# A change to a kernel

A Trainium2 kernel in raw Bass. Each change is traced through the code before it is run; then its result is given, and at the end why.

## The inputs

From the reference program:

~~~python
D_MODEL = 1024
BATCH = 1
SEQ = 1024
DEPTH = 2
DEC_BATCH = 8
DEC_SEQ = 1
PAST_LEN = 4096
PAGE_SIZE = 128
N_A_LAYERS = DEPTH // 2
N_B_LAYERS = DEPTH - N_A_LAYERS
HG_HEAD_K = 128
HG_HEADS = D_MODEL // HG_HEAD_K
HG_HEAD_V = D_MODEL // HG_HEADS
HG_KEY_DIM = HG_HEADS * HG_HEAD_K
HG_VAL_DIM = HG_HEADS * HG_HEAD_V
HG_CHUNK = 64
ATT_HEAD_DIM = 64
ATT_Q_HEADS = D_MODEL // ATT_HEAD_DIM
ATT_KV_HEADS = max(1, ATT_Q_HEADS // 8)
ATT_GROUP = ATT_Q_HEADS // ATT_KV_HEADS
ATT_Q_DIM = ATT_Q_HEADS * ATT_HEAD_DIM
WINDOW = 128
ATT_BLOCK = WINDOW
ROPE_THETA = 500000.0
ROT_DIM = ATT_HEAD_DIM // 4
NORM_EPS = 1e-6
MASK_VALUE = -1e30
kernel_name = 'yoco_hgrn2_swa_sink_decode_step'
F32 = jnp.float32
_drawn_inputs = setup_inputs
def setup_inputs(seed: int = 0) -> dict:
    key = jax.random.key(seed)
    ks = jax.random.split(key, 20)
    D = D_MODEL
    w_rows = min(WINDOW, PAST_LEN)
    a_in = 2 * HG_KEY_DIM + 2 * HG_VAL_DIM
    b_in = 2 * ATT_Q_DIM
    kv_out = 2 * ATT_KV_HEADS * ATT_HEAD_DIM
    nrm = jax.random.normal
    return {
        'x_prompt': nrm(ks[0], (BATCH, SEQ, D), F32),
        'x_sample': nrm(ks[1], (DEC_BATCH, DEC_SEQ, D), F32),
        'state_hgrn': 0.5 * nrm(ks[2], (N_A_LAYERS, DEC_BATCH, HG_HEADS, HG_HEAD_K, HG_HEAD_V), F32),
        'cache_k_win': nrm(ks[3], (DEC_BATCH, w_rows, ATT_KV_HEADS, ATT_HEAD_DIM), F32),
        'cache_v_win': nrm(ks[4], (DEC_BATCH, w_rows, ATT_KV_HEADS, ATT_HEAD_DIM), F32),
        'a_norm': 1.0 + 0.05 * nrm(ks[5], (N_A_LAYERS, D), F32),
        'a_w_in': nrm(ks[6], (N_A_LAYERS, D, a_in), F32) * D ** -0.5,
        'a_lb_logits': nrm(ks[7], (N_A_LAYERS, HG_KEY_DIM), F32),
        'a_gnorm': 1.0 + 0.05 * nrm(ks[8], (N_A_LAYERS, HG_HEAD_V), F32),
        'a_w_out': nrm(ks[9], (N_A_LAYERS, HG_VAL_DIM, D), F32) * HG_VAL_DIM ** -0.5,
        'kv_norm': 1.0 + 0.05 * nrm(ks[10], (D,), F32),
        'w_kv': nrm(ks[11], (D, kv_out), F32) * D ** -0.5,
        'b_norm': 1.0 + 0.05 * nrm(ks[12], (N_B_LAYERS, D), F32),
        'b_w_in': nrm(ks[13], (N_B_LAYERS, D, b_in), F32) * D ** -0.5,
        'b_sinks': nrm(ks[14], (N_B_LAYERS, ATT_Q_HEADS), F32),
        'b_w_out': nrm(ks[15], (N_B_LAYERS, ATT_Q_DIM, D), F32) * ATT_Q_DIM ** -0.5,
        'final_norm': 1.0 + 0.05 * nrm(ks[16], (D,), F32),
    }
def setup_inputs(seed=0):
    import zlib
    import numpy as np
    out = dict(_drawn_inputs(seed))
    spreads = {}
    factors = {'b_norm': 8.0, 'b_sinks': 8.0}
    for name, (base, spread) in spreads.items():
        noise = np.random.default_rng([zlib.crc32(name.encode()), seed]).standard_normal(out[name].shape)
        drawn = base * np.exp(spread * noise) if base else spread * noise
        out[name] = __import__('jax').numpy.asarray(drawn.astype(out[name].dtype))
    for name, factor in factors.items():
        out[name] = (out[name] * factor).astype(out[name].dtype)
    return out
~~~

## The kernel

This version passes the check below. Parts that the changes do not touch are left out, as marked.

~~~python
from contextlib import ExitStack
import concourse.bass as bass
from concourse import mybir
D = 1024
P = 128
KT = D // P
SEQ, DEC = 1024, 8
T = SEQ + DEC
NU = 3
TU = T // NU
TQ = T // 4
HEADS = 8
NC = SEQ // P
LEVELS = (1, 2, 4, 8, 16, 32, 64)
NL = len(LEVELS)
PIECES = ((1, 0), (2, 1), (2, 0), (3, 2), (3, 0), (3, 1))
# ... lines 17 to 30 left out
HK = KT // 2
NQ = 4 * NC
# ... lines 33 to 58 left out
        for m in range(HEADS - 1):
            slots[m + 1].append(("N", m, "act"))
    if it == HEADS + 1:
        slots[2].append(("N", HEADS - 1, "act"))
    return [g for s in slots for g in s]
GROUPS = [g for it in range(HEADS + 2) for g in turn_groups(it)]
GINDEX = {(name, r): i for i, (name, r, _) in enumerate(GROUPS)}
READ_COUNT = {}
for _who in ("act", "dve"):
    _n = 0
    for _g in GROUPS:
        if _g[2] == _who:
            _n += {"D": 2, "P": 3}.get(_g[0][0], 1)
            READ_COUNT[_g[0], _g[1]] = _n
NBANK_R = 5
def unit_bank(u):
    if u < 2 * NU:
        return u
    if u // NU == N_KV + 1:
        return (4, 5, 3)[u % NU]
    return u % (2 if NU * N_B2 <= u < NU * (N_BO + KT) else 3)
BEFORE = [max([v for v in range(u) if unit_bank(v) == unit_bank(u)], default=-1) for u in range(NU * NBLK)]
def gates_fill(s):
    return (36, 60, 90)[s + 3] if s < 0 else min(360, 90 + 270 * (s + 1) // 16)
def output_fill(s):
# ... lines 84 to 89 stand in the diff
def end_step(n):
    g = NU * (n - N_B2) + 2
    return -4 if g < 0 else GATE_END[g]
def half_step(h):
    if h < 6:
        return end_step(N_B2 + 2 + h // 2) + 1
    return h + 12 if h < KT else OUT_END[2 * KT + h - KT] + 1
def build(nc, ctx, ins, outs):
    fp32, fp32r, bf16, u8 = mybir.dt.float32, mybir.dt.float32r, mybir.dt.bfloat16, mybir.dt.uint8
    ALU, ACT = mybir.AluOpType, mybir.ActivationFunctionType
    AX = mybir.AxisListType
    x_d, w_d, gain_d, lbl_d, st_d, lmask_d, imask_d, ident_d, cs_d, amask_d, smask_d, sink_d, sinks_d, kc_d, vc_d, xt_d, xs_d = ins
    y_d, stp_d, sts_d, kwin_d, vwin_d = outs
    h1_d = nc.dram_tensor("h1_spill", [P, KT, T], fp32, kind="Internal").ap()
    vs_d = nc.dram_tensor("sample_values", [HEADS, P, DEC], fp32, kind="Internal").ap()
    rn_d = nc.dram_tensor("head_scales", [HEADS, 4, TQ], fp32, kind="Internal").ap()
    os_d = nc.dram_tensor("sample_outputs", [HEADS, DEC, P], fp32, kind="Internal").ap()
    sg_d = nc.dram_tensor("gate_spill", [P, HP, T], fp32, kind="Internal").ap()
    base = (nc.sbuf_base + 31) // 32 * 32
    at = [base]
    size = {fp32: 4, fp32r: 4, bf16: 2, u8: 1}
    def sb(name, shape, dt, cursor=at):
        n = size[dt]
        for s in shape[1:]:
            n *= s
# ... lines 115 to 119 left out
    XH, XL = sb("XH", [P, KT, T], fp32r), sb("XL", [P, KT, T], fp32r)
    AR = sb("AR", [P, KT, T], fp32r, [at[0]])
    A = sb("A", [P, KT, T], fp32)
# ... lines 123 to 168 left out
    VP = sb("VP", [P, NC, P], fp32, [rb_[0]])
    rb_[0] += 2 * 4 * NC * 192
    WXH, WXL = sb("WXH", [P, 2, HK, P], fp32r, [rb_[0]]), sb("WXL", [P, 2, HK, P], fp32r, [rb_[0] + 4 * T])
# ... lines 172 to 202 left out
    G = [ctx.enter_context(nc.psum_tensor(f"G{i}", [P, 512], fp32)) for i in range(3)]
    R = [ctx.enter_context(nc.psum_tensor(f"R{i}", [P, 512], fp32)) for i in range(NBANK_R)]
    U = [*G, *R[2:5]]
    RP = (R[3], R[4], R[0])
    def sem(name):
        return ctx.enter_context(nc.semaphore(name))
# ... lines 209 to 293 left out
    cache_in = sem("cache_in")
    d_qs = sem("d_qs")
    d_scores = sem("d_scores")
    d_copied = sem("d_copied")
    d_turned = sem("d_turned")
    d_max = sem("d_max")
    d_exp = sem("d_exp")
    d_prob = sem("d_prob")
    d_ptur = sem("d_ptur")
    d_pcop = sem("d_pcop")
    d_out = sem("d_out")
    d_done = sem("d_done")
    d_gated = sem("d_gated")
    sgd_in = sem("sgd_in")
    dve_small = sem("dve_small")
    gate_soft = sem("gate_soft")
    gate_log = sem("gate_log")
    gate_sig = sem("gate_sig")
    gate_silu = sem("gate_silu")
    sg_out = [sem(f"sg_out{i}") for i in range(NU)]
    sg_in = [sem(f"sg_in{i}") for i in range(2)]
    sc_done = sem("sc_done")
    sc_read = sem("sc_read")
    m_ready = sem("m_ready")
    p_exp = sem("p_exp")
# ... lines 319 to 324 stand in the diff
    gated = sem("gated")
    raw_half = [sem(f"raw_half{i}") for i in range(6)]
    sq2_done = sem("sq2_done")
    sq2_added = sem("sq2_added")
    rb2_done = sem("rb2_done")
    tile_hi = sem("tile_hi")
    tile_lo = sem("tile_lo")
    slice_hi = sem("slice_hi")
    slice_lo = sem("slice_lo")
    dec_hi = sem("dec_hi")
    dec_lo = sem("dec_lo")
    y_done = sem("y_done")
    y_pool = sem("y_pool")
    y_gain = sem("y_gain")
    y_out = sem("y_out")
    h1_out = (h1_out0, h1_out1)
    x_in = [ctx.enter_context(nc.semaphore(f"x_in{k}")) for k in range(KT)]
    raw_in = (raw_in0, raw_in1, raw_in2)
    def lower(ap, h):
        return ap.rearrange("p (n two h) -> p n two h", two=2, h=h)[:, :, 0, :]
    def upper(ap, h):
        return ap.rearrange("p (n two h) -> p n two h", two=2, h=h)[:, :, 1, :]
    def seg(i):
        return slice(i * TU, (i + 1) * TU)
    def half(i):
        return slice(i * 512, (i + 1) * 512)
# ... lines 351 to 357 left out
    def bank(r, name):
        return R[GINDEX[name, r] % NBANK_R]
# ... lines 360 to 364 left out
        at = SEQ - (SEQ >> (l - 1))
        return FP[:, at + odd:at + (SEQ >> l):2]
    def diagonals(r):
        return A[:, r, 0:32 * NC].rearrange("p (c w) -> p c w", c=NC)
    def split_tile(r, l):
        if l == 1 or r == HEADS - 1:
            return QM[:]
        at = 32 * NC
        return A[:, r:r + 2, :].rearrange("p m t -> p (m t)")[:, at:at + 32 * PW].rearrange("p (b w) -> p b w", w=PW)
# ... lines 374 to 382 left out
        at = SEQ - (SEQ >> (l - 1))
# ... lines 384 to 386 left out
    def query(q):
        return divmod(q, NC)
# ... lines 389 to 392 left out
    def half_tile(t, extra, h):
        at = SLOT[h % KT]
        return t[:, at // 2, HK * (at % 2):HK * (at % 2) + HK] if at < 6 else extra[:, at - 6]
    def raw_tile(h):
        at = SLOT[h % 6]
        return WR[:, at // 2, HK * (at % 2):HK * (at % 2) + HK]
    def res_tile(u):
        return RES[u % 6 // 3][:, seg(u % 3)]
    def pair(t, q):
        p, nb = query(q)
        return t[:, 2 * p:2 * p + 2, nb * P:(nb + 1) * P]
    def turned(kb):
        return PT[:].rearrange("p u (b j v w) -> p b j v u w", b=2, j=2, v=2)[:, kb]
    def two_banks(q):
        return q >= Q_TWO and q % NC != 0
    block = ctx.enter_context(nc.Block())
    @block.sync
    def _(sp):
# ... lines 411 to 414 left out
        def load_half(h):
            sp.wait_ge(*lo_value(N_B2 + 2 + h // 2 if h < 6 else N_BO + h - 6))
            ks = slice(0, HK) if h < KT else slice(HK, KT)
            sp.dma_start(raw_tile(h), w_d[N_BO + h % KT][:, ks]).then_inc(raw_half[h % 6], 16)
        sp.dma_start(WR[:, 0, 0:2], w_d[0][:, 0:2]).then_inc(first_in[0], 16)
        for k in range(KT):
            sp.dma_start(A[:, k, :], x_d[:, k, :]).then_inc(x_in[k], 16)
# ... lines 422 to 455 left out
        def sample_outputs(p):
# ... lines 457 to 460 left out
            sp.dma_start(A[:, p, SEQ:T], os_d[p].rearrange("n e -> e n"), allow_slow_non_contiguous=True).then_inc(os_in, 16)
# ... lines 462 to 530 left out
        def store_gate(g):
            j, i = divmod(g, NU)
            sp.wait_ge(gate_silu, g + 1)
            sp.dma_start(sg_d[:, j, seg(i)], EV2[:, seg(i)]).then_inc(sg_out[i], 16)
# ... lines 535 to 549 left out
        def second_residual(u):
            i, m = divmod(u, KT)
            if u == 0:
                sp.wait_ge(d_done, 1)
                sp.wait_ge(h1_out0, 16 * HK)
                sp.wait_ge(h1_out1, 16 * HK)
            if u >= 6:
                sp.wait_ge(unit_read, out_unit(0, 0, 0) + u - 5)
            sp.dma_start(res_tile(u), h1_d[:, m, seg(i)]).then_inc(x_in[u % 6], 16)
        def store_output(i, m):
            sp.wait_ge(y_done, KT * i + m + 1)
            sp.dma_start(y_d[:, m, seg(i)], H1[:, m, seg(i)]).then_inc(y_out, 16)
        for s in range(-3, NQ + 1):
            if 0 <= s + 1 < NQ:
# ... lines 564 to 567 left out
            for h in range(6, 2 * KT):
                if half_step(h - 6) + 1 == s and s < NQ:
# ... lines 570 to 573 left out
            if s == 12:
                sp.dma_start(SGD[:, 0:HK], sg_d[:, 0:HK, SEQ:T]).then_inc(sgd_in, 16)
# ... lines 576 to 578 left out
            if s == 20:
                stored_gates(HP - 1)
                sp.dma_start(SGD[:, HK:HP], sg_d[:, HK:HP, SEQ:T]).then_inc(sgd_in, 16)
# ... lines 582 to 584 left out
        for h in range(6, 2 * KT):
            if half_step(h - 6) + 1 >= NQ:
# ... lines 587 to 593 left out
    def _(pool):
# ... lines 595 to 599 left out
        def rest_part(n):
            pool.wait_ge(hi_done, n + 1)
            nc.gpsimd.tensor_tensor(WL[:, n % 3], WR[:, n % 3], WH[:, n % 3].bitcast(fp32), ALU.subtract
# ... lines 603 to 620 left out
        def update_k(r, l):
# ... lines 622 to 625 left out
            elif l in (1, 3, 6) and copied(r):
                pool.wait_ge(k_copied, 3 * r + (1, 3, 6).index(l) + 1)
# ... lines 628 to 683 left out
        def gate_product(g):
            i = g % NU
            pool.wait_ge(gate_sig, g + 1)
            nc.gpsimd.tensor_tensor(EV2[:, seg(i)], EV2[:, seg(i)], EV[:, seg(i)], ALU.mult).then_inc(gate_silu, 1)
        def normalise(q):
            keys = slice(P if q % NC == 0 else 0, 2 * P)
# ... lines 690 to 705 left out
        def cut_slice(q):
            pool.wait_ge(slice_hi, q - 15)
            nc.gpsimd.tensor_tensor(pair(AR, q), pair(A, q), pair(XL, q).bitcast(fp32), ALU.subtract
                                    ).then_inc(slice_lo, 1)
        for s in range(-3, NQ + 1):
            if 0 <= s + 1 < NQ:
# ... lines 712 to 720 left out
        for i in range(NU):
            for m in range(KT if i < NU - 1 else KT - 1):
                u = KT * i + m
                pool.wait_ge(sq2_done, u + 1)
                if m == 0:
                    ins = nc.gpsimd.tensor_copy(SQA[:, seg(i)], SQ[:, u % 2])
                else:
                    pool.wait_ge(sq2_added, u)
                    ins = nc.gpsimd.tensor_tensor(SQA[:, seg(i)], SQA[:, seg(i)], SQ[:, u % 2], ALU.add)
                ins.then_inc(sq2_added, 1)
        pool.wait_ge(rb2_done, NU + 1)
        for m in range(6, KT):
            pool.wait_ge(y_gain, m - 5)
            nc.gpsimd.tensor_tensor(H1[:, m, seg(2)], H1[:, m, seg(2)], RB[:, seg(2)], ALU.mult).then_inc(y_pool, 1)
    @block.scalar
    def _(act):
# ... lines 737 to 810 left out
        def spread_diagonal(r):
            act.wait_ge(read_dve, READ_COUNT["P3", r])
            for v in range(4):
                rows = slice(32 * v, 32 * v + 32)
                ins = nc.scalar.activation(AT[rows, :, rows], diagonals(r)[rows], ACT.Copy)
            ins.then_inc(at_spread, 1)
        def copy_head(p):
            for name, cols in (("O0", half(0)), ("O1", half(1))):
                act.wait_ge(group_done, group_value(p, name))
                nc.scalar.activation(A[:, p, cols], bank(p, name)[:], ACT.Copy).then_inc(read_act, 1)
# ... lines 821 to 824 left out
        def square_head(m):
# ... lines 826 to 831 left out
            nc.scalar.activation(SQN[:], A[:, m, :], ACT.Square).then_inc(sqn_done, 1)
# ... lines 833 to 849 left out
        for k in range(KT):
            act.wait_ge(x_in[k], 16)
            nc.scalar.activation(XH[:, k, :], A[:, k, :], ACT.Copy, scale=gain[:, GAIN_A, k:k + 1]).then_inc(x_hi_act, 1)
# ... lines 853 to 875 left out
        for i in range(2):
            act.wait_ge(spread, i + 1)
            nc.scalar.activation(RB[:, half(i)], R[i][:], ACT.Copy).then_inc(rb_done, 1)
        act.wait_ge(spread, 3)
        nc.scalar.activation(RB[:, SEQ:T], R[0][:, 0:DEC], ACT.Copy).then_inc(rb_done, 1)
# ... lines 881 to 911 left out
        def cut_output(k):
            act.wait_ge(g_done, k + 1)
            nc.scalar.activation(GR[:, GAT[k], :], A[:, k, :], ACT.Copy).then_inc(cut_hi, 1)
# ... lines 915 to 940 left out
        def rms(turn):
            act.wait_ge(sums_done, turn)
            for i in range(NU):
                ins = nc.scalar.activation(RB[:, seg(i)], R[i][:, 0:TU], ACT.Ln, scale=1.0 / D, bias=eps[:])
            ins.then_inc(ln_done, 1)
            act.wait_ge(ln_done, turn)
            nc.scalar.activation(RB[:], RB[:], ACT.Exp, scale=-0.5).then_inc(rb1_done, 1)
        for m in range(KT):
            prepare(N_AO + m + 2)
            act.wait_ge(unit_read, NU * (N_AO + m) + 3)
            nc.scalar.activation(XL[:, m, :], H1[:, m, :], ACT.Copy).then_inc(cut_hi, 1)
# ... lines 952 to 957 left out
        for i in range(2):
            act.wait_ge(v_turned, i + 1)
            nc.scalar.activation(VP[:, 4 * i:4 * i + 4], R[3 + i][:].rearrange("p (c w) -> p c w", c=4), ACT.Copy
                                 ).then_inc(vp_done, 1)
        def gate_softplus(n, i):
# ... lines 963 to 966 left out
            chained(nc.scalar.activation(EV2[:, seg(i)], EV[:, seg(i)], ACT.Abs))
            chained(nc.scalar.activation(EV2[:, seg(i)], EV2[:, seg(i)], ACT.Exp, scale=-1.0))
            nc.scalar.activation(EV2[:, seg(i)], EV2[:, seg(i)], ACT.Ln, bias=1.0).then_inc(gate_soft, 1)
        def gate_exponential(g):
            act.wait_ge(gate_log, g + 1)
            nc.scalar.activation(EV2[:, seg(g % NU)], EV2[:, seg(g % NU)], ACT.Exp).then_inc(gate_sig, 1)
# ... lines 973 to 978 left out
        for j in range(HP):
            for i in range(NU):
# ... lines 981 to 985 left out
                nc.scalar.activation(KE[:, seg(i)], G[i][:, 0:TU], ACT.Copy).then_inc(q_raw, 1)
        def exponentials(q):
            keys = slice(P if q % NC == 0 else 0, 2 * P)
# ... lines 989 to 992 left out
                                     scale=-1.0, accum_out=sm[:, 2, i:i + 1])
            act.wait_ge(m_ready, q + 1)
            nc.scalar.activation(sm[:, 3, :], sm[:, 1, :], ACT.Exp).then_inc(p_exp, 1)
        def copy_early(q):
            keys = slice(256 if q % NC == 0 else 0, 512)
            act.wait_ge(pt_done, q + 1)
            if q:
                act.wait_ge(pv_done, q)
            nc.scalar.activation(PT[:, 0, keys], R[2][:, keys], ACT.Copy).then_inc(pt_early, 1)
        def cut_slice(q):
            act.wait_ge(gated, q + 1)
            act.wait_ge(unit_done, NU * N_BO)
            nc.scalar.activation(pair(XL, q), pair(A, q), ACT.Copy).then_inc(slice_hi, 1)
        for s in range(-3, NQ + 1):
            if 0 <= s < NQ:
                copy_early(s)
            if s >= 17:
                cut_slice(s - 1)
            for n in range(N_B2 + 2, N_BO):
                if end_step(n - 3) + 1 == s:
                    prepare(n)
            for h in range(2 * KT):
                if half_step(h) == s:
                    prepare_half(h)
            if s == 5:
# ... lines 1018 to 1025 stand in the diff
                nc.scalar.activation(XL[:, 0:HK, seg(i)], A[:, 0:HK, seg(i)], ACT.Copy).then_inc(tile_hi, 1)
            if s == 22:
                act.wait_ge(d_gated, 2)
                nc.scalar.activation(XL[:, HK:HP, SEQ:T], A[:, HK:HP, SEQ:T], ACT.Copy).then_inc(dec_hi, 1)
            for g in range(NU * (HP - BG_FIRST)):
                if GATE_END[g] + 2 == s:
                    gate_exponential(NU * BG_FIRST + g)
            for g in range(NU * (HP - BG_FIRST)):
                if GATE_END[g] + 1 == s:
                    gate_softplus(N_B2 + g // NU, g % NU)
            if 0 <= s + 2 < NQ:
                exponentials(s + 2)
        for h in range(KT, 2 * KT):
            if half_step(h) > NQ:
                prepare_half(h)
        def rms_segment(i):
            act.wait_ge(sums_done, i + 2)
            nc.scalar.activation(RB[:, seg(i)], R[i][:, 0:TU], ACT.Ln, scale=1.0 / D, bias=eps[:]).then_inc(ln_done, 1)
            act.wait_ge(ln_done, i + 2)
            act.wait_ge(gated, NQ)
            nc.scalar.activation(RP[i][:, 0:TU], RB[:, seg(i)], ACT.Exp, scale=-0.5).then_inc(rb2_done, 1)
            if i == NU - 1:
                act.wait_ge(rb2_done, NU)
                nc.scalar.activation(RB[:, seg(i)], RB[:, seg(i)], ACT.Exp, scale=-0.5).then_inc(rb2_done, 1)
        for i in range(NU):
            for m in range(KT):
# ... lines 1052 to 1055 left out
                nc.scalar.activation(SQ[:, u % 2], H1[:, m, seg(i)], ACT.Square).then_inc(sq2_done, 1)
                if i == 2 and m >= 6:
                    act.wait_ge(sq2_done, u + 1)
                    nc.scalar.activation(H1[:, m, seg(i)], H1[:, m, seg(i)], ACT.Copy, scale=gain[:, GAIN_F, m:m + 1]
# ... lines 1060 to 1063 left out
        for m in range(6, KT):
            act.wait_ge(y_pool, m - 5)
            act.dma_start(y_d[:, m, seg(2)], H1[:, m, seg(2)]).then_inc(y_out, 16)
    @block.vector
    def _(dve):
        def rest_part(n):
            dve.wait_ge(hi_done, n + 1)
            nc.vector.tensor_tensor(WL[:, n % 3], WR[:, n % 3], WH[:, n % 3].bitcast(fp32), ALU.subtract
                                    ).then_inc(lo_dve, 1)
        def prepare_half(h):
            dve.wait_ge(hi_done, N_BO + h + 1)
            nc.vector.tensor_tensor(half_tile(WL, WXL, h), raw_tile(h), half_tile(WH, WXH, h).bitcast(fp32), ALU.subtract
                                    ).then_inc(lo_dve, 1)
        def evacuate(u, i, dst):
            dve.wait_ge(unit_done, u + 1)
            nc.vector.tensor_tensor(dst[:, seg(i)], U[unit_bank(u)][:, 0:TU], RB[:, seg(i)], ALU.mult).then_inc(unit_read, 1)
# ... lines 1080 to 1090 left out
        def merge_pair(r, l):
# ... lines 1092 to 1095 left out
            to = quarters(A[:, r, 0:32 * NC], l)
# ... lines 1097 to 1100 left out
        def copy_level(r, l):
# ... lines 1102 to 1107 left out
            for first in range(0, P, 2 * h):
                for odd in range(2):
                    rows = slice(first + h * odd, first + h * odd + h)
                    ins = nc.vector.tensor_copy(at[first:first + h, :, odd, first + h:first + 2 * h],
                                                data[rows, :, odd, first // 2:first // 2 + h])
# ... lines 1113 to 1192 left out
        def apply_norm(m):
            dve.wait_ge(rn_in, 16 * (m + 1))
            nc.vector.scalar_tensor_tensor(A[:, m, :], A[:, m, :], gain[:, GAIN_O, m:m + 1], RN[:], ALU.mult, ALU.mult
                                           ).then_inc(norm_done, 1)
        def apply_gate(m):
# ... lines 1198 to 1201 left out
            nc.vector.tensor_tensor(A[:, m, :], A[:, m, :], SG[m % 2][:], ALU.mult).then_inc(g_done, 1)
        nc.vector.memset(ones[:], 1.0).then_inc(setup_dve, 1)
        for b in R:
# ... lines 1205 to 1208 left out
        for k in range(KT):
            g = gain[:, GAIN_A, k:k + 1]
            dve.wait_ge(x_hi_act, k + 1)
            nc.vector.scalar_tensor_tensor(XL[:, k, :], A[:, k, :], g, XH[:, k, :].bitcast(fp32), ALU.mult, ALU.subtract
                                           ).then_inc(x_lo, 1)
        dve.wait_ge(lbl_in, 16)
        nc.vector.tensor_tensor(lbw[:, 1], lbw[:, 0], lbw[:, 0], ALU.subtract).then_inc(setup_dve, 1)
        for i in range(NU):
            dve.wait_ge(unit_done, i + 1)
            nc.vector.tensor_copy(RAWF[:, seg(i)], U[unit_bank(i)][:, 0:TU]).then_inc(unit_read, 1)
# ... lines 1219 to 1229 left out
        nc.vector.tensor_tensor(lb2[:, :, 0], lbw[:, 3], lbw[:, 3], ALU.subtract).then_inc(lb_done, 1)
# ... lines 1231 to 1297 left out
        def cut_output(k):
            dve.wait_ge(cut_hi, k + 1)
            nc.vector.tensor_tensor(AR[:, k, :], A[:, k, :], GR[:, GAT[k], :].bitcast(fp32), ALU.subtract).then_inc(cut_lo, 1)
# ... lines 1301 to 1328 left out
        def add_residual(m, i):
# ... lines 1330 to 1332 left out
            nc.vector.tensor_tensor(H1[:, m, seg(i)], G[i][:, 0:TU], RESO[m % 2][:, seg(i)], ALU.add
                                    ).then_inc(unit_read, 1)
        def cut_stream(m):
# ... lines 1336 to 1338 left out
            nc.vector.tensor_tensor(XH[:, m, :], H1[:, m, :], XL[:, m, :].bitcast(fp32), ALU.subtract
# ... lines 1340 to 1350 left out
        for b in R[0:2]:
# ... lines 1352 to 1369 left out
        def gate_raw2(n, i):
# ... lines 1371 to 1375 left out
            nc.vector.tensor_tensor(EV[:, seg(i)], G[unit_bank(u)][:, 0:TU], RB[:, seg(i)], ALU.mult
                                    ).then_inc(unit_read, 1)
        def gate_minimum(g):
            i = g % NU
            dve.wait_ge(gate_soft, g + 1)
            nc.vector.scalar_tensor_tensor(EV2[:, seg(i)], EV[:, seg(i)], 0.0, EV2[:, seg(i)], ALU.min, ALU.subtract
                                           ).then_inc(gate_log, 1)
        for j in range(BG_FIRST):
            for i in range(NU):
# ... lines 1385 to 1387 left out
                if j == 0 and i == 0:
                    dve.wait_ge(v_turned, 3)
                    nc.vector.tensor_copy(VN[:], R[2][0:DEC, 0:P]).then_inc(vn_done, 1)
# ... lines 1391 to 1395 left out
        for j in range(HP):
            for i in range(NU):
# ... lines 1398 to 1400 left out
                nc.vector.tensor_tensor(A[:, j, seg(i)], G[i][:, 0:TU], CS[:, 0, seg(i)], ALU.mult).then_inc(unit_read, 1)
# ... lines 1402 to 1408 left out
            nc.vector.tensor_tensor(A[:, j, :], A[:, j, :], KE2[:], ALU.add).then_inc(q_rot, 1)
        dve.wait_ge(q_rot, HP)
        def minima(q):
            keys = slice(P if q % NC == 0 else 0, 2 * P)
            sm = small[:, q % 2]
            h = 4 * (q // NC)
            if q >= 2:
                dve.wait_ge(pt_done, q - 1)
            for jj in range(2):
                dve.wait_ge(sc_done, 2 * q + 2)
                for v in range(2):
                    i = 2 * jj + v
                    ps = R[v][:, 2 * P * jj:2 * P * (jj + 1)]
                    ins = nc.vector.tensor_tensor_reduce(
                        out=SP_[q % 2][:, i, keys], in0=ps[:, keys], in1=amask[:, keys], scale=1.0,
                        scalar=sink[:, h + i:h + i + 1], op0=ALU.add, op1=ALU.min, accum_out=sm[:, 0, i:i + 1])
                ins.then_inc(sc_read, 1)
            dve.wait_ge(sc_read, 2 * q + 2)
            nc.vector.tensor_tensor(sm[:, 1, :], sm[:, 0, :], sink[:, h:h + 4], ALU.subtract).then_inc(m_ready, 1)
# ... lines 1428 to 1432 left out
        def copy_late(q):
            keys = slice(256 if q % NC == 0 else 0, 512)
            dve.wait_ge(pt_done, q + 1)
            if q:
                dve.wait_ge(pv_done, q)
            nc.vector.tensor_copy(PT[:, 1, keys], R[3][:, keys]).then_inc(pt_late, 1)
        def gate_output(q):
            dve.wait_ge(pv_done, q + 1)
            dve.wait_ge(sg_in[q % 2], 16 * (q // 2 + 1))
            if two_banks(q):
                for u in range(2):
                    part = slice(64 * u, 64 * u + 64)
                    ins = nc.vector.tensor_tensor(pair(A, q)[:, :, part], (R[4], G[2])[u][:, 0:P].rearrange(
                        "p (j w) -> p j w", j=2), SGR[:, q % 2, :, part], ALU.mult)
                ins.then_inc(gated, 1)
                return
            nc.vector.tensor_tensor(pair(A, q), R[4][:, 0:2 * P].rearrange("p (j w) -> p j w", j=2), SGR[:, q % 2],
                                    ALU.mult).then_inc(gated, 1)
        def first_half(t):
            u = out_unit(0, 0, 0) + t
            i, m = divmod(t, KT)
            dve.wait_ge(unit_done, u + 1)
            dve.wait_ge(x_in[t % 6], 16 * (t // 6 + 2))
            nc.vector.tensor_tensor(H1[:, m, seg(i)], G[unit_bank(u)][:, 0:TU], res_tile(t), ALU.add
                                    ).then_inc(unit_read, 1)
        def second_half(i, m):
            u = out_unit(1, i, m)
            dve.wait_ge(unit_done, u + 1)
            nc.vector.tensor_tensor(H1[:, m, seg(i)], G[unit_bank(u)][:, 0:TU], H1[:, m, seg(i)], ALU.add
                                    ).then_inc(unit_read, 1)
        def outputs(i, m):
            dve.wait_ge(rb2_done, i + 1)
            nc.vector.scalar_tensor_tensor(H1[:, m, seg(i)], H1[:, m, seg(i)], gain[:, GAIN_F, m:m + 1], RP[i][:, 0:TU],
                                           ALU.mult, ALU.mult).then_inc(y_done, 1)
        def sample_gates(a, b, turn):
            dve.wait_ge(sgd_in, 16 * turn)
            dve.wait_ge(d_done, 1)
            nc.vector.tensor_tensor(A[:, a:b, SEQ:T], A[:, a:b, SEQ:T], SGD[:, a:b], ALU.mult).then_inc(d_gated, 1)
        for s in range(-3, NQ + 1):
            if 0 <= s + 1 < NQ:
# ... lines 1473 to 1482 stand in the diff
            for g in range(NU * (HP - BG_FIRST)):
                if GATE_END[g] + 1 == s:
                    gate_minimum(NU * BG_FIRST + g)
            for n in range(N_B2 + 2, N_BO):
                if end_step(n - 3) + 1 == s:
                    prepare(n)
            for h in range(2 * KT):
                if half_step(h) == s:
                    prepare_half(h)
            for t in range(NU * KT):
                if OUT_END[t] == s:
                    first_half(t)
            if s == -3:
                chained(nc.vector.memset(QS[:], 0.0))
                nc.vector.tensor_copy(QS[0:64, :, 0, :], A[0:64, :, SEQ:T].rearrange("p j b -> p b j"))
                nc.vector.tensor_copy(QS[64:P, :, 1, :], A[64:P, :, SEQ:T].rearrange("p j b -> p b j")
                                      ).then_inc(d_qs, 1)
            if s == 2:
                dve.wait_ge(d_scores, 1)
                nc.vector.tensor_copy(SST[:], G[2][:, 0:P])
                nc.vector.tensor_tensor(SSN[:, P:], G[2][:, P:P + DEC], smask[:], ALU.add).then_inc(d_copied, 1)
            if s == 4:
                dve.wait_ge(d_turned, 1)
                chained(nc.vector.tensor_copy(SSN[:, 0:P], G[2][:, 2 * P:3 * P]))
                chained(nc.vector.reduce_max(dsm[:, 0:1], SSN[:], AX.X))
                chained(nc.vector.tensor_tensor(dsm[:, 0:1], dsm[:, 0:1], sinks[:], ALU.max))
                chained(nc.vector.tensor_scalar(dsm[:, 1:2], dsm[:, 0:1], -1.0, None, ALU.mult))
                nc.vector.tensor_tensor(dsm[:, 2:3], dsm[:, 1:2], sinks[:], ALU.add).then_inc(d_max, 1)
            if s == 6:
                dve.wait_ge(d_exp, 1)
                chained(nc.vector.tensor_tensor(dsm[:, 3:4], dsm[:, 3:4], dsm[:, 4:5], ALU.add))
                chained(nc.vector.reciprocal(dsm[:, 4:5], dsm[:, 3:4]))
                nc.vector.tensor_scalar(SSN[:], SSN[:], dsm[:, 4:5], None, ALU.mult).then_inc(d_prob, 1)
            if s == 8:
                dve.wait_ge(d_ptur, 1)
                nc.vector.tensor_copy(PST[:], G[2][:, 0:P])
                nc.vector.tensor_copy(PSN[:], G[2][0:DEC, P:2 * P]).then_inc(d_pcop, 1)
            if s == 10:
                dve.wait_ge(d_out, 1)
                res = G[2][:, 2 * P:3 * P].rearrange("p (b v j) -> p b v j", b=DEC, v=2)
                nc.vector.tensor_copy(A[0:64, :, SEQ:T].rearrange("p j b -> p b j"), res[0:64, :, 0, :])
                nc.vector.tensor_copy(A[64:P, :, SEQ:T].rearrange("p j b -> p b j"), res[64:P, :, 1, :]
# ... lines 1525 to 1535 stand in the diff
                dve.wait_ge(dec_hi, 1)
                nc.vector.tensor_tensor(AR[:, HK:HP, SEQ:T], A[:, HK:HP, SEQ:T], XL[:, HK:HP, SEQ:T].bitcast(fp32),
                                        ALU.subtract).then_inc(dec_lo, 1)
        for h in range(KT, 2 * KT):
            if half_step(h) > NQ:
                prepare_half(h)
        for i in range(NU):
            for m in range(KT):
                second_half(i, m)
                if i and m >= 3:
                    outputs(i - 1, m - 3)
            if i:
                for m in range(KT - 3, KT):
                    outputs(i - 1, m)
        for m in range(6):
            outputs(2, m)
    @block.tensor
    def _(pe):
        def streams(n, k):
            if n < N_AO:
                return XH[:, k, :], XL[:, k, :]
            if n < N_KV:
                return GR[:, GAT[k], :], AR[:, k, :]
            return XL[:, k, :], XH[:, k, :]
        def start_unit(n, i):
# ... lines 1561 to 1568 left out
        def product(n, i, k, p):
            xh, xl = streams(n, k)
            w, x = ((WH, xh), (WH, xl), (WL, xh))[p]
            return nc.tensor.matmul(U[unit_bank(NU * n + i)][:, 0:TU], w[:, n % 3, k, :], x[:, seg(i)],
# ... lines 1573 to 1601 left out
        def transposed(r, name, src):
            b = [open_group(r, f"{name}{i}") for i in range(2)]
            for c in range(NC):
                for i in range(2):
                    rows = slice(64 * i, 64 * i + 64)
                    ins = nc.tensor.transpose(b[i][:, 64 * c:64 * c + 64], src[rows, c * P:(c + 1) * P], ident[rows, rows])
# ... lines 1608 to 1690 left out
        def spread_scale():
            pe.wait_ge(rstd_done, 1)
            pe.wait_ge(masks_in, 16 * 3)
            for c in range(NC):
                ins = nc.tensor.matmul(R[c // 4][:, (c % 4) * P:(c % 4 + 1) * P], RSTD[:, c:c + 1].broadcast_to([P, P]),
# ... lines 1696 to 1699 left out
            nc.tensor.matmul(R[0][:, 0:DEC], RSTD[0:DEC, NC:NC + 1].broadcast_to([DEC, P]), ident[0:DEC, 0:DEC],
                             start=True, stop=True).then_inc(spread, 1)
        pe.wait_ge(setup_dve, 1)
        for _ in range(WARM):
            nc.tensor.matmul(G[2][:, 0:P], ones[:], ones[:], start=True, stop=True)
# ... lines 1705 to 1770 left out
        def chase(n, ready, done, sums=None):
# ... lines 1772 to 1782 left out
        def stream_sums():
            pe.wait_ge(sq1_added, KT)
            for i in range(NU):
                ins = nc.tensor.matmul(R[i][:, 0:TU], ones[:], SQA1[:, seg(i)], start=True, stop=True)
# ... lines 1787 to 1794 left out
        for i in range(2):
            for c in range(4):
                ins = nc.tensor.transpose(R[3 + i][:, c * P:(c + 1) * P], RES[0][:, (4 * i + c) * P:(4 * i + c + 1) * P],
# ... lines 1798 to 1800 left out
        nc.tensor.transpose(R[2][0:DEC, 0:P], RES[0][:, SEQ:T], ident[:]).then_inc(v_turned, 1)
# ... lines 1802 to 1805 left out
        def scores(q):
            p, nb = query(q)
            keys = slice(P if nb == 0 else 0, 2 * P)
            tok = slice((nb - 1) * P + keys.start, (nb + 1) * P)
            if q:
                pe.wait_ge(sc_read, 2 * q)
            else:
                pe.wait_ge(q_rot, HP)
                pe.wait_ge(kb_done, 1)
            for jj in range(2):
                for v in range(2):
                    rows = slice(64 * v, 64 * v + 64)
                    if nb == 0:
                        ins = nc.tensor.matmul(R[v][:, 2 * P * jj + P:2 * P * (jj + 1)], pair(A, q)[rows, jj],
                                               KNEG[rows, tok], start=True, stop=True)
                        continue
                    for u in range(0, P, 64):
                        ins = nc.tensor.matmul(R[v][u:u + 64, 2 * P * jj + u:2 * P * jj + u + 192],
                                               pair(A, q)[rows, jj, u:u + 64],
                                               KNEG[rows, tok.start + u:tok.start + u + 192], start=True, stop=True)
                ins.then_inc(sc_done, 1)
        def turn(q):
            pe.wait_ge(p_done, q + 1)
            if q:
                pe.wait_ge(pt_early, q)
                pe.wait_ge(pt_late, q)
            for kb in key_blocks(q):
                for i in range(4):
                    for u in range(2):
                        rows, cols = slice(64 * u, 64 * u + 64), slice(256 * kb + 64 * i, 256 * kb + 64 * i + 64)
# ... lines 1836 to 1841 stand in the diff
            pe.wait_ge(pt_late, q + 1)
            if q:
                pe.wait_ge(gated, q)
            blocks = key_blocks(q)
# ... lines 1846 to 1863 stand in the diff
                    rows = slice(64 * v, 64 * v + 64)
                    ins = nc.tensor.matmul(R[4][rows, 0:2 * P].rearrange("p (j u w) -> p j u w", j=2, u=2),
                                           VP[:, nb - 1 + kb, rows], turned(kb)[:, :, v], start=(kb == blocks[0]), stop=(kb == 1))
            ins.then_inc(pv_done, 1)
        def gates_part(a, b):
            for t in range(a, b):
                g, w = divmod(t, 24)
                n, i = N_B2 + g // NU, g % NU
                if w == 0:
                    start_unit(n, i)
                ins = product(n, i, w // 3, w % 3)
                if w == 23:
                    ins.then_inc(unit_done, 1)
        def output_product(f, i, m, w):
            u, h = out_unit(f, i, m), KT * f + m
            k, p = divmod(w, 3)
            if w == 0:
                pe.wait_ge(*lo_value(N_BO + h))
                pe.wait_ge(unit_read, BEFORE[u] + 1)
            wh, wl = half_tile(WH, WXH, h), half_tile(WL, WXL, h)
            xh, xl = XL[:, HK * f + k, seg(i)], AR[:, HK * f + k, seg(i)]
            wt, x = ((wh, xh), (wh, xl), (wl, xh))[p]
            return nc.tensor.matmul(G[unit_bank(u)][:, 0:TU], wt[:, k, :], x, start=(w == 0), stop=(w == 11))
        def output_part(a, b):
            for t in range(a, b):
                g, w = divmod(t, 12)
                i, m = divmod(g, KT)
                if m == 0 and w == 0:
                    pe.wait_ge(tile_lo, i + 1)
                ins = output_product(0, i, m, w)
                if w == 11:
                    ins.then_inc(unit_done, 1)
        def segment_sums(i):
            last = i == NU - 1
            pe.wait_ge(sq2_added, KT * (i + 1) - last)
            ins = nc.tensor.matmul(R[i][:, 0:TU], ones[:], SQA[:, seg(i)], start=True, stop=not last)
            if last:
                pe.wait_ge(sq2_done, KT * (i + 1))
                ins = nc.tensor.matmul(R[i][:, 0:TU], ones[:], SQ[:, (KT * i + KT - 1) % 2], start=False, stop=True)
            ins.then_inc(sums_done, 1)
# ... lines 1904 to 1915 stand in the diff
                output_part(output_fill(s - 1), output_fill(s))
            if s == 1:
                pe.wait_ge(d_qs, 1)
                pe.wait_ge(cache_in, 32)
                pe.wait_ge(unit_read, NU * N_B2)
                for b in range(DEC):
                    nc.tensor.matmul(G[2][:, 16 * b:16 * b + 16], RES[0][:, b * P:(b + 1) * P],
                                     QS[:, b].rearrange("p v j -> p (v j)"), start=True, stop=True)
                nc.tensor.matmul(G[2][:, P:P + DEC], QS[:].rearrange("p b v j -> p (b v j)"), KSN[:], start=True,
                                 stop=True).then_inc(d_scores, 1)
            if s == 3:
                pe.wait_ge(d_copied, 1)
                pe.wait_ge(vn_done, 1)
                nc.tensor.transpose(G[2][:, 2 * P:3 * P], SST[:], ident[:]).then_inc(d_turned, 1)
            if s == 7:
                pe.wait_ge(d_prob, 1)
                nc.tensor.transpose(G[2][:, 0:P], SSN[:, 0:P], ident[:])
                nc.tensor.transpose(G[2][0:DEC, P:2 * P], SSN[:, P:], ident[:]).then_inc(d_ptur, 1)
            if s == 9:
                pe.wait_ge(d_pcop, 1)
                nc.tensor.matmul(G[2][:, 2 * P:3 * P], VN[:], PSN[:], start=True, stop=False)
                for b in range(DEC):
                    cols = slice(2 * P + 16 * b, 2 * P + 16 * b + 16)
                    pc = slice(16 * b, 16 * b + 16)
                    ins = nc.tensor.matmul(G[2][:, cols], RES[1][:, b * P:(b + 1) * P], PST[:, pc], start=False,
# ... lines 1941 to 1946 stand in the diff
            for m in range(KT):
                if i == 0 and m == 2:
                    pe.wait_ge(gated, NQ)
                for w in range(12):
                    ins = output_product(1, i, m, w)
                ins.then_inc(unit_done, 1)
                if i and m == 2:
                    segment_sums(i - 1)
        segment_sums(2)
def kernel(**inputs):
    import numpy as np
    from concourse import bacc
    from concourse.bass_utils import run_bass_kernel_spmd
    f = np.float32
    v = {k: np.asarray(a) for k, a in inputs.items()}
    def features_first(a):
        return a.reshape(KT, P, -1).transpose(1, 0, 2)
    x = np.concatenate([v["x_prompt"][0], v["x_sample"][:, 0]], 0).T
    pair = np.arange(16).reshape(2, HP).T.reshape(-1)
    qcols = (pair[:, None] * 64 + np.arange(64)).reshape(-1)
    def blocks(w):
        return w.reshape(KT, P, -1, P).transpose(2, 1, 0, 3)
    wa, wb = v["a_w_in"][0], v["b_w_in"][0]
    heads = np.stack([blocks(wa[:, c * D:(c + 1) * D]) for c in (1, 0, 2)], 1).reshape(3 * HEADS, P, KT, P)
    bg = blocks(wb[:, D:][:, qcols])
# ... lines 1972 to 1977 left out
    row = tok % 32
    lmask = [row[:, None] == 2 * np.arange(16)[None]]
    for h in (2, 8):
# ... lines 1981 to 1983 left out
        parts = lmask[-(32 // (4 * h)) * len(PIECES):]
        lmask += parts * (NC - 1)
# ... lines 1986 to 2012 left out
    ins = [nc.dram_tensor(k, a.shape, mybir.dt.from_np(a.dtype), kind="ExternalInput").ap() for k, a in arrays.items()]
# ... lines 2014 to 2021 left out
~~~

## The check

Each version is built for the chip and then run in the instruction-level simulator with its race detector on. The run must end, and the outputs must be finite and agree with the reference within bounds. A version can fail by a data race, a semaphore race, a deadlock, NaN or inf, wrong values, a read of memory that it has not written, or a refusal by the build. The simulator fills memory that was never written with NaN and refuses most reads of bytes that still belong to an earlier tile. The race detector takes semaphore waits and drains, with what follows from them, as order. Queue order serves between TensorE's matmuls and transposes, except in the row-tile case below; on another engine it does not order a compute instruction's write after an earlier compute instruction's read, whatever the distance. It also counts as data races, when nothing orders them, two engines on one PSUM bank and 32-partition quadrant, reads included; two matmuls from different row tiles of one tiling mode into one bank and quadrant; and two Pool instructions in which different Q7 cores both read or both write the same 16 partitions, the cores being counted from each operand's start partition. A wait on an engine's compute instruction covers its earlier compute instructions. Most reads of SBUF or PSUM bytes last written under another tensor's name are refused, padding included.

## Change 1, to the kernel above

~~~diff
--- before.py
+++ after.py
@@ -84,6 +84,7 @@
     return 18 * max(0, s - 15)
 GATE_END = [min(s for s in range(-3, NQ) if gates_fill(s) >= 24 * (g + 1)) for g in range(NU * (HP - BG_FIRST))]
 OUT_END = [min(s for s in range(NQ) if output_fill(s) >= 12 * (g + 1)) for g in range(NU * KT)]
+TILE_STEP = (15, 18, 22)
 SLOT = (2, 3, 4, 5, 0, 1, 6, 7)
 def out_unit(f, i, m):
     return NU * N_BO + NU * KT * f + KT * i + m
@@ -319,6 +320,7 @@
     rd_done = sem("rd_done")
     p_done = sem("p_done")
     pt_done = sem("pt_done")
+    pv_most = sem("pv_most")
     pt_early = sem("pt_early")
     pt_late = sem("pt_late")
     pv_done = sem("pv_done")
@@ -1018,8 +1020,8 @@
                 act.wait_ge(d_max, 1)
                 nc.scalar.activation(SSN[:], SSN[:], ACT.Exp, bias=dsm[:, 1:2], accum_out=dsm[:, 3:4])
                 nc.scalar.activation(dsm[:, 4:5], dsm[:, 2:3], ACT.Exp).then_inc(d_exp, 1)
-            if 15 <= s < 18:
-                i = s - 15
+            if s in TILE_STEP:
+                i = TILE_STEP.index(s)
                 act.wait_ge(unit_done, NU * (N_BO - 1) + i + 1)
                 act.wait_ge(gated, (11, 14, 16)[i])
                 act.wait_ge(d_gated, 1)
@@ -1473,10 +1475,15 @@
                 denominators(s + 1)
             if 0 <= s - 1:
                 gate_output(s - 1)
+            if 0 <= s + 2 < NQ:
+                minima(s + 2)
             if 0 <= s < NQ:
                 copy_late(s)
-            if 0 <= s + 2 < NQ:
-                minima(s + 2)
+            if s in TILE_STEP:
+                i = TILE_STEP.index(s)
+                dve.wait_ge(tile_hi, i + 1)
+                nc.vector.tensor_tensor(AR[:, 0:HK, seg(i)], A[:, 0:HK, seg(i)], XL[:, 0:HK, seg(i)].bitcast(fp32),
+                                        ALU.subtract).then_inc(tile_lo, 1)
             for g in range(NU * (HP - BG_FIRST)):
                 if GATE_END[g] == s:
                     gate_raw2(N_B2 + g // NU, g % NU)
@@ -1525,11 +1532,6 @@
                                       ).then_inc(d_done, 1)
             if s == 14:
                 sample_gates(0, HK, 1)
-            if 15 <= s < 18:
-                i = s - 15
-                dve.wait_ge(tile_hi, i + 1)
-                nc.vector.tensor_tensor(AR[:, 0:HK, seg(i)], A[:, 0:HK, seg(i)], XL[:, 0:HK, seg(i)].bitcast(fp32),
-                                        ALU.subtract).then_inc(tile_lo, 1)
             if s == 21:
                 sample_gates(HK, HP, 2)
             if s == 22:
@@ -1836,6 +1838,19 @@
                         ins = nc.tensor.transpose(R[2 + u][:, cols], SP_[q % 2][rows, i, kb * P:(kb + 1) * P],
                                                   ident[rows, rows])
             ins.then_inc(pt_done, 1)
+        def quarter_values(q, n, *parts):
+            nb = query(q)[1]
+            for u, (kb, kh) in enumerate(parts):
+                ks = slice(64 * kh, 64 * kh + 64)
+                for v in range(2):
+                    rows = slice(64 * v, 64 * v + 64)
+                    ins = nc.tensor.matmul((R[4], G[2])[u][rows, 0:P].rearrange("p (j w) -> p j w", j=2),
+                                           VP[ks, nb - 1 + kb, rows], turned(kb)[ks, :, v, u], start=(n == 0), stop=(n == 2))
+            return ins
+        def rest_values(q):
+            if two_banks(q):
+                pe.wait_ge(pv_most, sum(two_banks(v) for v in range(q + 1)))
+                quarter_values(q, 2, (0, 1), (1, 0)).then_inc(pv_done, 1)
         def values(q):
             p, nb = query(q)
             pe.wait_ge(pt_early, q + 1)
@@ -1846,18 +1861,8 @@
             if two_banks(q):
                 if q == Q_TWO:
                     pe.wait_ge(d_done, 1)
-                for near in range(2):
-                    for u in range(2):
-                        kb = u ^ near
-                        ks = slice(64 * kb ^ 64, (64 * kb ^ 64) + 64) if near else slice(0, P)
-                        for v in range(2):
-                            rows = slice(64 * v, 64 * v + 64)
-                            ins = nc.tensor.matmul(
-                                (R[4], G[2])[u][rows, 0:P].rearrange("p (j w) -> p j w", j=2),
-                                VP[ks, nb - 1 + kb, rows],
-                                turned(kb)[ks, :, v, u],
-                                start=not near, stop=bool(near))
-                ins.then_inc(pv_done, 1)
+                quarter_values(q, 0, (0, 0), (0, 1))
+                quarter_values(q, 1, (1, 0), (1, 1)).then_inc(pv_most, 1)
                 return
             for kb in blocks:
                 for v in range(2):
@@ -1904,12 +1909,14 @@
         for s in range(-3, NQ):
             if s >= 1:
                 values(s - 1)
-            if s >= 0:
-                turn(s)
             if s == 0:
                 pe.wait_ge(vp_done, 2)
             if 0 <= s + 2 < NQ:
                 scores(s + 2)
+            if s >= 1:
+                rest_values(s - 1)
+            if s >= 0:
+                turn(s)
             if s < 16:
                 gates_part(gates_fill(s - 1) if s > -3 else 0, gates_fill(s))
             else:
@@ -1941,6 +1948,7 @@
                                            stop=(b == DEC - 1))
                 ins.then_inc(d_out, 1)
         values(NQ - 1)
+        rest_values(NQ - 1)
         pe.wait_ge(dec_lo, 1)
         for i, ready in enumerate((11, 14, 16)):
             pe.wait_ge(slice_lo, ready)
~~~

### Trace

1. Hunks in order.
 - `TILE_STEP = (15, 18, 22)` is added at module level.
 - `pv_most` is a new semaphore.
 - ACT's cut of `XL[:, 0:HK, seg(i)]` moves from steps 15, 16, 17 to 15, 18, 22.
 - DVE issues `minima(s + 2)` (R[0], R[1], SP_) before `copy_late(s)` (R[3], PT). The `AR` cut moves to just after `copy_late`, at the new steps.
 - The old DVE cut block is removed.
 - `quarter_values` and `rest_values` are added (R[4], G[2], VP, PT, `pv_most`, `pv_done`).
 - The two-bank branch of `values` is rewritten.
 - The PE step order becomes values, scores, rest, turn.
 - `rest_values(NQ - 1)` is added in the tail.

2. Coverage of the sum. The old code gave bank u=0 all of block 0 and the first half of block 1 (`64 * kb ^ 64` = 0 for kb=1). Bank u=1 got all of block 1 and the second half of block 0. The new u=0 gets (0,0), (1,0), (0,1). The new u=1 gets (0,1), (1,1), (1,0). These are the same keys, each once. `start=(n == 0)` opens each bank and `stop=(n == 2)` closes it. v=0 and v=1 write partitions 0-63 and 64-127, which are different quadrants, so neither start clears the other's bits. The Trainium skill's PSUM page puts the clear at bank × written quadrants. The values are equal up to rounding.

3. Operand shapes. `turned(kb)` has axes p, j, v, u, w, so `[ks, :, v, u]` is 64 × 2 × 64. The output is `0:P` seen as 2 × 64. `VP[ks, nb - 1 + kb, rows]` is 64 × 64. Both inputs start at 64·kh and the output at 64·v, which are legal positions. Two-bank queries have nb ≥ 1, so index nb-1 is in range.

4. Do different row tiles meet in one bank? n=0 and n=1: R[4] gets kh=0 both times, and G[2] gets kh=1 both times. n=2: R[4] gets kh=1 and G[2] gets kh=0, a changed row tile in both banks. Queue order does not serve here. `pe.wait_ge(pv_most, sum(...))` precedes n=2. For the first two-bank query the sum is 1. For the next it is 2, and each `values` call increments once, on its last n=1 matmul. That wait covers the earlier matmuls, so the collision is closed.

5. The next query's n=0 puts row tile 0 into R[4] after row tile 64 wrote it. `values(q)` has `pe.wait_ge(gated, q)`. The `gated` increment for q-1 follows DVE's `dve.wait_ge(pv_done, q + 1)` for that query, which `rest_values` raises. That also closes the K=128 and K=64 switches around single-bank queries, and DVE's reads of both banks.

6. Other users between n=1 and n=2. Only `scores(s + 2)` is interposed, on R[0] and R[1]. G[2] is absent from gate and first-half units: `u % 2` applies for `NU * N_B2 <= u < NU * (N_BO + KT)`. The sample work in G[2] ends with `d_done`, awaited at `q == Q_TWO`. In the tail, second-half m=2 is the first G[2] unit and has `pe.wait_ge(gated, NQ)`, so q=31 is fully read.

7. Is PT overwritten while the rest part still reads it? `copy_early(q)` and `copy_late(q)` wait `pv_done` ≥ q. For a two-bank q-1 that value comes from `rest_values(q - 1)`, not from `pv_most`. A single-bank query still increments at the end of `values`, and `rest_values` does nothing for it. The count is one per query, 32 in all.

8. Deadlock on the loop order. At PE step s, `scores(s + 2)` waits `sc_read` ≥ 2(s+2), raised by `minima(s + 1)` at DVE step s-1.
 - That minima needs `pt_done` ≥ s, from `turn(s - 1)` in PE step s-1, and `sc_done` 2s+4, from `scores(s + 1)` in PE step s-1. Both are earlier.
 - Sample s=0: scores(2) needs minima(1), which needs scores(1) at PE step -1 and has no pt wait, as q<2.
 - Sample s=12: scores(14) needs minima(13) at DVE step 11, which needs turn(11) at PE step 11.
 - Last, s=31: no scores; values(30), rest(30), turn(31).

9. Does minima ahead of copy_late close a cycle? DVE step s: `gate_output(s - 1)` needs rest(s-1), which needs scores(s+2), closed in step 8. `minima(s + 2)` needs `pt_done` ≥ s+1, that is `turn(s)`. `turn(s)` waits `pt_late` ≥ s, from copy_late(s-1) in DVE step s-1, and `p_done` for query s. The latter comes from Pool's normalise, in omitted lines, fed by denominators(s) at DVE step s-1. `copy_late(s)` is awaited only by values(s) in PE step s+1. There is no cycle in the printed lines.

10. `vp_done` at s=0 now precedes turn(0). It depends on ACT copies placed ahead of ACT's attention loop, so it cannot wait on turn(0). It orders ACT's read of R[3] before turn(0) writes it.

11. Do the tile cuts arrive in time? `output_fill(s)` = 18(s-15). i=0 starts at t=0, PE step 16; cut at 15. i=1 starts at t=96: fill(20)=90, fill(21)=108, so PE step 21; cut at 18. i=2 starts at t=192: fill(25)=180, fill(26)=198, so PE step 26; cut at 22. All three `tile_lo` waits come after their producing step.

12. Waits of the moved cuts.
 - Step 15: unit g=12 ends when fill ≥ 312. fill(12)=309 and fill(13)=326, so it ends at step 13. `gated` 11 and `d_gated` 1 (DVE step 14) are earlier. DVE blocks on `tile_hi` before `gate_raw2` of g=14 (GATE_END 15), but ACT's cut precedes its own gate work in that step.
 - Step 18: ACT first does `cut_slice(17)`, needing `gated` 18, which DVE's gate_output(17) raises earlier in DVE step 18. `half_step(6)` = 18, so ACT's prepare_half(6) also precedes the cut, and DVE's counterpart comes after it. ACT's half body is omitted. Its raw load is issued at SP step `half_step(0) + 1` = 9.
 - Step 22: cut_slice(21) needs `gated` 22, from gate_output(21) in DVE step 22. `dec_hi` needs `d_gated` 2 from DVE step 21.

13. AR and A share bytes: AR takes a copied cursor just before A. Could a later move let someone read A under the old name after AR wrote it? Scores for q ≤ 15 finish by PE step 13. gate_output for seg(0) is q ≤ 10, for seg(1) q ≤ 13 and for seg(2) q ≤ 15, matching (11, 14, 16). Sample gates for 0:HK run at step 14 and `d_gated` covers them. `cut_slice` for q ≥ 16 touches rows 4-7, disjoint from 0:HK. DVE's overwrite of A follows ACT's read through `tile_hi`.

14. PE reads `XL` and `AR` after `tile_lo`, which implies `tile_hi`. XL's earlier readers, the gate matmuls, end at `unit_done` NU·(N_BO-1)+i+1. All three waits remain with the moved ACT block.

15. Weighing. No fault is found. The riskiest new access is the n=2 matmul into R[4] and G[2] from the opposite row tile, and `pe.wait_ge(pv_most, sum(two_banks(v) for v in range(q + 1)))` closes it. Residual risk lies in omitted ACT and Pool lines. The forecast is a pass.

Verdict before the run: it passes the check (chance of passing: 89 in 100).

### Result

The version passed the check.

## Why change 1 passed

A near version failed with a data race:

~~~text
PsumBankConflict: PSUM bank conflict (core 0): PE WRITE(R4) and the earlier PE WRITE(R4) both use PSUM bank 7, partitions 0-31, and nothing orders them: the earlier instruction is PE instruction #5985 and engine PE is only synchronized with PE instructions through #5955. PSUM collision: two Tensor Engine matmuls from different row tiles (stationary operands at SBUF partitions 0 and 64, tiling mode 64x64) write the same PSUM bank quadrant (partitions 0-63 and 0-63) without ordering. The PE array runs different row tiles of one tiling mode concurrently; on trn2 this is NRT error 1004 (PSUM_COLLISION) at 4 or more fp32 columns per matmul and silently wrong sums at 1-2 columns.
[cut]
~~~

From that version to this one (the hunks that bear on the fault; 4 others are left out):

~~~diff
--- before.py
+++ after.py
@@ -320,4 +321,5 @@
     p_done = sem("p_done")
     pt_done = sem("pt_done")
+    pv_most = sem("pv_most")
     pt_early = sem("pt_early")
     pt_late = sem("pt_late")
@@ -1837,4 +1839,17 @@
                                                   ident[rows, rows])
             ins.then_inc(pt_done, 1)
+        def quarter_values(q, n, *parts):
+            nb = query(q)[1]
+            for u, (kb, kh) in enumerate(parts):
+                ks = slice(64 * kh, 64 * kh + 64)
+                for v in range(2):
+                    rows = slice(64 * v, 64 * v + 64)
+                    ins = nc.tensor.matmul((R[4], G[2])[u][rows, 0:P].rearrange("p (j w) -> p j w", j=2),
+                                           VP[ks, nb - 1 + kb, rows], turned(kb)[ks, :, v, u], start=(n == 0), stop=(n == 2))
+            return ins
+        def rest_values(q):
+            if two_banks(q):
+                pe.wait_ge(pv_most, sum(two_banks(v) for v in range(q + 1)))
+                quarter_values(q, 2, (0, 1), (1, 0)).then_inc(pv_done, 1)
         def values(q):
             p, nb = query(q)
@@ -1847,13 +1862,6 @@
                 if q == Q_TWO:
                     pe.wait_ge(d_done, 1)
-                for n, parts in enumerate((((0, 0), (0, 1)), ((1, 0), (1, 1)), ((0, 1), (1, 0)))):
-                    for u, (kb, kh) in enumerate(parts):
-                        ks = slice(64 * kh, 64 * kh + 64)
-                        for v in range(2):
-                            rows = slice(64 * v, 64 * v + 64)
-                            ins = nc.tensor.matmul(
-                                (R[4], G[2])[u][rows, 0:P].rearrange("p (j w) -> p j w", j=2),
-                                VP[ks, nb - 1 + kb, rows], turned(kb)[ks, :, v, u], start=(n == 0), stop=(n == 2))
-                ins.then_inc(pv_done, 1)
+                quarter_values(q, 0, (0, 0), (0, 1))
+                quarter_values(q, 1, (1, 0), (1, 1)).then_inc(pv_most, 1)
                 return
             for kb in blocks:
@@ -1902,10 +1910,12 @@
             if s >= 1:
                 values(s - 1)
-            if s >= 0:
-                turn(s)
             if s == 0:
                 pe.wait_ge(vp_done, 2)
             if 0 <= s + 2 < NQ:
                 scores(s + 2)
+            if s >= 1:
+                rest_values(s - 1)
+            if s >= 0:
+                turn(s)
             if s < 16:
                 gates_part(gates_fill(s - 1) if s > -3 else 0, gates_fill(s))
@@ -1939,4 +1949,5 @@
                 ins.then_inc(d_out, 1)
         values(NQ - 1)
+        rest_values(NQ - 1)
         pe.wait_ge(dec_lo, 1)
         for i, ready in enumerate((11, 14, 16)):
~~~

The easiest place to break is the last contribution of a two-bank query. In `quarter_values`, n=0 and n=1 feed R[4] from rows 0-63 and G[2] from rows 64-127; n=2, called with `(0, 1), (1, 0)`, swaps the two row tiles. The deciding rule is stated in the checker's description, the message and the Trainium skill's PSUM page: matmuls from different row tiles of one tiling mode into one bank and quadrant need ordering beyond queue order.

The near version ran the same three rounds in one loop with no wait. Its message names two writes to R4, stationary partitions 0 and 64, mode 64x64, with PE synchronised only through #5955 while the earlier write is #5985. The pair is likely an n=0 or n=1 write and the n=2 write of one query. This version increments `pv_most` on the last n=1 matmul, and `rest_values` waits for the running count before n=2. A wait covers the earlier instructions, so both banks are ordered. `scores(s + 2)` stands between, on R[0] and R[1] only, and `pv_done` now comes only after n=2 for such queries.

The kernel before the change needed no such wait: each bank saw 128-row matmuls and then one 64-row tile, and the next query waits `gated`.

On a chip. No chip run of this version is shown, and a pass in the simulator leaves that open.

The trace in hindsight. The forecast was right. Step 4 decided it: the row tile changes in both banks at n=2, and the `pv_most` wait comes first. Step 5 covers the change back for the next query. One statement is false. Step 9: "`copy_late(s)` is awaited only by values(s) in PE step s+1"; `turn(s + 1)` also waits for it, through `pe.wait_ge(pt_late, q)`. Both stand in PE step s+1, so no cycle follows. Steps 9 and 12 leaned partly on left-out Pool and ACT lines. The result settles those doubts for the simulator: the moved cuts and the new orders of minima and turn neither deadlock nor race there.

To carry over. When a contraction split by key halves lets one PSUM bank receive matmuls from two row tiles of one tiling mode, list the row tile of each matmul per bank and quadrant, and require a semaphore wait or an explicit drain at each change of tile, including the change back for the next query.
